# A change to a kernel

A Trainium2 kernel in Tile for eight cores. Each change is traced through the code before it is run; then its result is given, and at the end why.

## The inputs

From the reference program:

~~~python
D_MODEL = 1024
BATCH = 1
SEQ = 1024
DEPTH = 1
CHUNK = 64
SUB = 16
N_SUB = CHUNK // SUB
EPS = 1e-6
A_HEADS = 8
A_DK = 128
A_KEY = A_HEADS * A_DK
A_DV = D_MODEL // A_HEADS
B_HEADS = 4
B_KEY = D_MODEL // 2
B_DK = B_KEY // B_HEADS
B_DV = D_MODEL // B_HEADS
B_RANK = 16
B_GATE_NORM = 16.0
C_HEADS = 8
C_DK = 128
C_KEY = C_HEADS * C_DK
C_DV = D_MODEL // C_HEADS
C_CONV = 4
C_QKV = 2 * C_KEY + D_MODEL
D_FF = 4 * D_MODEL
N_BRANCH = 3
SPLITS = (A_KEY, A_KEY, D_MODEL, D_MODEL,
          B_KEY, B_KEY, D_MODEL, B_RANK, D_MODEL,
          C_QKV, C_HEADS, C_HEADS, D_MODEL,
          N_BRANCH * D_MODEL)
N_IN = 2 * A_KEY + 2 * D_MODEL + 2 * B_KEY + 2 * D_MODEL + B_RANK + C_QKV + 2 * C_HEADS + D_MODEL + N_BRANCH * D_MODEL
kernel_name = 'hybrid_hgrn2_gla_gdn_encoder'
_first_inputs = setup_float32
_narrow_inputs = setup_float32
~~~

The reference program's inputs, by name, type and shape, before any split over the cores:

~~~text
x: bfloat16 [1, 1024, 1024]
ln_mix_pre: bfloat16 [1, 1024]
ln_mix_post: bfloat16 [1, 1024]
ln_mlp_pre: bfloat16 [1, 1024]
ln_mlp_post: bfloat16 [1, 1024]
w_in: bfloat16 [1, 1024, 14368]
hgrn_lb_logits: bfloat16 [1, 1024]
gla_w_gk: bfloat16 [1, 16, 512]
gla_b_gk: bfloat16 [1, 512]
gdn_conv: bfloat16 [1, 4, 3072]
gdn_a_log: bfloat16 [1, 8]
gdn_dt_bias: bfloat16 [1, 8]
hgrn_onorm: bfloat16 [1, 128]
gla_onorm: bfloat16 [1, 256]
gdn_onorm: bfloat16 [1, 128]
w_out: bfloat16 [1, 1024, 1024]
w_up: bfloat16 [1, 1024, 4096]
w_down: bfloat16 [1, 4096, 1024]
~~~

## The kernel

This version passes the check below.

~~~python
from contextlib import ExitStack
import ml_dtypes
import numpy as np
import concourse.bass as bass
import concourse.tile as tile
from concourse import mybir
from concourse.kernels.custom_comms.mesh import (
    tile_mesh_allgather_device,
    tile_mesh_alltoall_device,
)
BF = mybir.dt.bfloat16
F32 = mybir.dt.float32
AF = mybir.ActivationFunctionType
OP = mybir.AluOpType
GROUPS = [list(range(8))]
T = 1024
D = 1024
EPS = 1e-6
NG = 8
C = 128
C_AQ, C_AF, C_AI, C_AG = 0, 1024, 2048, 3072
C_BQ, C_BK, C_BV, C_BGK, C_BG = 4096, 4608, 5120, 6144, 6160
C_CQ, C_CK, C_CV, C_CA, C_CG, C_M = 7184, 8208, 9232, 10256, 10272, 11296
def input_shard_spec():
    eight = ("core_a", "core_b", "hbm")
    return {
        "gla_w_gk": (None, None, ("core_a", "core_b")),
        "gla_b_gk": (None, ("core_a", "core_b")),
        "gdn_a_log": (None, eight),
        "gdn_dt_bias": (None, eight),
    }
def _constants():
    i = np.arange(128)
    j_, i_ = np.meshgrid(i, i, indexing="ij")
    low = j_ < i_
    def lev(s):
        return low & (j_ // (2 * s) == i_ // (2 * s)) & (j_ // s != i_ // s)
    gla = [low & (j_ // 16 != i_ // 16), lev(8), lev(4), lev(2), lev(1), j_ == i_]
    gla = np.stack(gla, 1).reshape(128, -1)
    gdn = np.stack([lev(1 << k).T for k in range(7)], 1).reshape(128, -1)
    ident = np.eye(128)
    upper = (j_ <= i_) * 1.0
    ones = np.ones((128, 128))
    cb = np.concatenate([ident, gdn, upper, ones], 1)
    cf = np.concatenate([upper, ones], 1)
    sel = np.zeros((8, 16))
    for r in range(8):
        sel[r, r] = 1
        sel[r, 8] = r % 2
        sel[r, 9] = 1 - r % 2
    return (
        cb.astype(ml_dtypes.bfloat16),
        cf.astype(np.float32),
        sel.astype(np.float32),
        gla.astype(np.uint8),
    )
def kernel(tc: tile.TileContext, ins: dict, outs: list) -> None:
    nc = tc.nc
    V, A, P, PE = nc.vector, nc.scalar, nc.gpsimd, nc.tensor
    out = outs[0]
    ins = {n: v[:] for n, v in ins.items()}
    X_AX = mybir.AxisListType.X
    x2d = ins["x"][0]
    w_in = ins["w_in"][0]
    def mm(o, lhsT, rhs, start=True, stop=True, **kw):
        return PE.matmul(o, lhsT, rhs, start=start, stop=stop, **kw)
    def flat(a):
        return a.rearrange("p g c -> p (g c)")
    def bc(a, n):
        return a.unsqueeze(2).to_broadcast([128, a.shape[1], n])
    with ExitStack() as es:
        const = es.enter_context(tc.tile_pool(name="const", bufs=1))
        keep = es.enter_context(tc.tile_pool(name="keep", bufs=1))
        np_cb, np_cf, np_sel, np_gm = _constants()
        d_cb = nc.inline_tensor(np_cb, name="cb")
        d_cf = nc.inline_tensor(np_cf, name="cf")
        d_sel = nc.inline_tensor(np_sel, name="sel")
        d_gm = nc.inline_tensor(np_gm, name="gm")
        pid = nc.sync.partition_id()
        pid_a = A.partition_id()
        es.enter_context(tc.block(schedule_with_timeline_sim=True))
        A.preload_act_table_set("natural_log_exp_and_others")
        cb = const.tile([128, np_cb.shape[1]], BF, name="cbt")
        cf = const.tile([128, np_cf.shape[1]], F32, name="cft")
        gm = const.tile([128, 6, 128], mybir.dt.uint8, name="gm")
        sel = const.tile([128, 16], F32, name="selt")
        ident = cb[:, 0:128]
        gdnm = cb[:, 128 : 128 + 896].rearrange("p (l c) -> p l c", l=7)
        upb = cb[:, 1024:1152]
        oneb = cb[:, 1152:1280]
        upf = cf[:, 0:128]
        onef = cf[:, 128:256]
        par = const.tile([128, 32], F32, name="par")
        alog = const.tile([128, 2], BF, name="alog")
        mhalf = const.tile([128, 16], F32, name="mhalf")
        P.memset(mhalf[:], -0.5)
        yG = keep.tile([128, 8, 128], BF, name="yG")
        yGB = keep.tile([128, 8, 256], BF, name="yGB")
        def rsqrt(o, ss, scale, n):
            V.tensor_scalar(out=o, in0=ss, scalar1=scale, scalar2=EPS, op0=OP.mult, op1=OP.add)
            P.tensor_tensor(out=o, in0=o, in1=mhalf[:, 0:n], op=OP.pow)
        es1 = ExitStack()
        ph = es1.enter_context(tc.tile_pool(name="ph1", bufs=1))
        rot = es1.enter_context(tc.tile_pool(name="rot", bufs=2))
        espj = ExitStack()
        pj = espj.enter_context(tc.psum_pool(name="pj", bufs=2, side="right"))
        sc = es1.enter_context(tc.psum_pool(name="sc", bufs=3))
        gl = es1.enter_context(tc.psum_pool(name="gl", bufs=2))
        ac = es1.enter_context(tc.psum_pool(name="ac", bufs=1))
        esw = ExitStack()
        pw = esw.enter_context(tc.tile_pool(name="pw", bufs=1, side="right"))
        esx = ExitStack()
        px = esx.enter_context(tc.tile_pool(name="px", bufs=1))
        rx = esx.enter_context(tc.tile_pool(name="rx", bufs=4))
        def ps_pj():
            return pj.tile([128, 512], F32, name="pj")
        def ps_sc():
            return sc.tile([128, 512], F32, name="sc")
        def ps_gl():
            return gl.tile([128, 512], F32, name="gl")
        def ps_scb():
            return sc.tile([128, 1024], BF, name="sc")
        def ps_ac():
            return ac.tile([128, 512], F32, name="ac")
        W = {}
        def wcols(c0, n, dyn):
            a = w_in[:, bass.ds(pid * 128 + c0, n)] if dyn == 1 else (
                w_in[:, bass.ds((pid // 2) * n + c0, n)] if dyn == 2 else w_in[:, c0 : c0 + n])
            return a.rearrange("(k p) c -> p k c", p=128)
        def loadw(name, cols, tag=None):
            w = pw.tile([128, 8, sum(n for _, n, _ in cols)], BF, name=f"w_{tag or name}")
            o = 0
            for c0, n, dyn in cols:
                nc.sync.dma_start(out=w[:, :, o : o + n], in_=wcols(c0, n, dyn))
                o += n
            W[name] = w
        xts = [px.tile([128, 2, D], BF, name=f"xt{i}") for i in range(4)]
        def loadx(i):
            nc.sync.dma_start(out=xts[i][:], in_=x2d[i * 256 : (i + 1) * 256, :].rearrange("(a p) d -> p a d", p=128))
        loadx(0)
        lnb = px.tile([128, D], BF, name="lnb")
        nc.scalar.dma_start(out=lnb[:], in_=ins["ln_mix_pre"].to_broadcast([128, D]))
        nc.scalar.dma_start(out=cb[:, 0:128], in_=d_cb[:, 0:128])
        loadx(1)
        loadw("ck", [(C_CK, 128, 1)])
        loadx(2)
        loadx(3)
        loadw("tok", [(C_AI, 128, 1), (C_CA, 16, 0)])
        prow = ph.tile([32, 128], BF, name="prow")
        P.memset(prow[:], 0.0)
        for r0, n, src in (
            (0, 8, ins["ln_mlp_pre"][0].rearrange("(r c) -> r c", c=128)),
            (8, 1, ins["gla_b_gk"]),
        ):
            nc.sync.dma_start(out=prow[r0 : r0 + n, :], in_=src)
        conv = ins["gdn_conv"][0]
        for t in range(3):
            nc.sync.dma_start(
                out=prow[12 + 4 * t : 16 + 4 * t, :],
                in_=conv[:, bass.ds(pid * 128 + t * 1024, 128)],
            )
        wgk = ph.tile([16, 128], BF, name="wgk")
        nc.sync.dma_start(out=wgk[:], in_=ins["gla_w_gk"][0])
        nc.sync.dma_start(out=alog[:, 0:1], in_=ins["gdn_a_log"].to_broadcast([128, 1]))
        nc.sync.dma_start(out=alog[:, 1:2], in_=ins["gdn_dt_bias"].to_broadcast([128, 1]))
        nc.sync.dma_start(
            out=sel[:],
            in_=d_sel[bass.ds(pid, 1), :].to_broadcast([128, 16]),
        )
        nc.sync.dma_start(out=cf[:], in_=d_cf[:, :])
        loadw("cv", [(C_CV, 128, 1)])
        loadw("cq", [(C_CQ, 128, 1)])
        nc.sync.dma_start(out=cb[:, 128:], in_=d_cb[:, 128:])
        loadw("tokb", [(C_BV, 256, 2), (C_BGK, 16, 0)])
        loadw("bk", [(C_BK, 128, 2)])
        loadw("bq", [(C_BQ, 128, 2)])
        nc.sync.dma_start(out=gm[:].rearrange("p l c -> p (l c)"), in_=d_gm[:, :])
        loadw("af", [(C_AF, 128, 1)], "ck")
        loadw("aq", [(C_AQ, 128, 1)], "cv")
        loadw("gb", [(C_BG, 256, 2), (C_M + 1024, 256, 2)])
        loadw("g", [(C_AG, 128, 1), (C_CG, 128, 1), (C_M, 128, 1), (C_M + 2048, 128, 1)])
        onw = const.tile([128, 512], BF, name="onw")
        for o, c, n in ((0, 128, "hgrn_onorm"), (128, 128, "gdn_onorm"), (256, 256, "gla_onorm")):
            nc.sync.dma_start(out=onw[:, o : o + c], in_=ins[n].to_broadcast([128, c]))
        hT = pw.tile([128, 8, T], BF, name="hT")
        for i in range(8):
            xi = xts[i // 2][:, i % 2, :]
            ss = rx.tile([128, 1], F32, name="ss")
            junk = px.tile([128, D], BF, name="junk")
            A.activation(out=junk[:], in_=xi, func=AF.Square, accum_out=ss[:])
            lnv = rx.tile([128, 1], F32, name="lnv")
            A.activation(out=lnv[:], in_=ss[:], func=AF.Ln, scale=1.0 / D, bias=EPS)
            rs = rx.tile([128, 1], F32, name="rs")
            A.activation(out=rs[:], in_=lnv[:], func=AF.Exp, scale=-0.5)
            h = rx.tile([128, D], BF, name="h")
            if i in (1, 4, 6):
                xl = px.tile([128, D], BF, name=f"xl{i}")
                P.tensor_tensor(out=xl[:], in0=xi, in1=lnb[:], op=OP.mult)
                V.tensor_scalar(out=h[:], in0=xl[:], scalar1=rs[:], scalar2=None, op0=OP.mult)
            else:
                V.scalar_tensor_tensor(out=h[:], in0=xi, scalar=rs[:], in1=lnb[:], op0=OP.mult, op1=OP.mult)
            pt = ps_scb()
            for d in range(8):
                PE.transpose(pt[:, d * 128 : (d + 1) * 128], h[:, d * 128 : (d + 1) * 128], ident)
            dst = hT[:, :, i * 128 : (i + 1) * 128]
            src = pt[:].rearrange("p (d t) -> p d t", d=8)
            if i % 3 == 1:
                A.copy(out=dst, in_=src)
            else:
                V.tensor_copy(out=dst, in_=src)
        hTo = pw.tile([128, 8, 512], BF, name="hTo")
        A.dma_start(out=hTo[:], in_=hT[:, :, bass.ds((pid_a % 2) * 512, 512)])
        esx.close()
        gd = es1.enter_context(tc.tile_pool(name="gd", bufs=1, reuse_waits="tile"))
        rg = es1.enter_context(tc.tile_pool(name="rg", bufs=2, reuse_waits="tile"))
        pst = ps_scb()
        PE.transpose(pst[:, 0:32], prow[:, :], cb[0:32, 0:32])
        V.tensor_copy(out=par[:], in_=pst[:, 0:32])
        dg = ph.tile([128, 12, 128], BF, name="dg")
        for j in range(12):
            V.tensor_scalar(out=dg[:, j, :], in0=ident, scalar1=par[:, 12 + j : 13 + j], scalar2=None, op0=OP.mult)
        def proj(w, half):
            p = ps_pj()
            for k in range(8):
                mm(p[:], w[:, k, :], hT[:, k, half * 512 : (half + 1) * 512], start=(k == 0), stop=(k == 7))
            return p
        def hs(h):
            return slice(h * 512, (h + 1) * 512)
        vtok = ph.tile([128, NG, 128], BF, name="vtok")
        cab = ph.tile([128, NG, 16], F32, name="cab")
        for g in range(NG):
            p = ps_pj()
            for k in range(8):
                mm(p[:, 0:144], hT[:, k, g * 128 : (g + 1) * 128], W["tok"][:, k, :], start=(k == 0), stop=(k == 7))
            A.copy(out=vtok[:, g, :], in_=p[:, 0:128])
            V.tensor_copy(out=cab[:, g, :], in_=p[:, 128:144])
        own = sel[:, 0:8].unsqueeze(1).to_broadcast([128, NG, 8])
        ca = ph.tile([128, NG], F32, name="ca")
        cbt = ph.tile([128, NG], F32, name="cbeta")
        for dst, o in ((ca, 0), (cbt, 8)):
            scr8 = rot.tile([128, NG, 8], F32, name="scr8")
            V.tensor_tensor(out=scr8[:], in0=cab[:, :, o : o + 8], in1=own, op=OP.mult)
            V.reduce_sum(out=dst[:], in_=scr8[:], axis=X_AX)
        early = []
        def act_e(**kw):
            early.append(A.activation(**kw))
        beta = ph.tile([128, NG], F32, name="beta")
        act_e(out=beta[:], in_=cbt[:], func=AF.Exp, scale=-1.0)
        V.tensor_scalar(out=beta[:], in0=beta[:], scalar1=1.0, scalar2=None, op0=OP.add)
        V.reciprocal(out=beta[:], in_=beta[:])
        la = ph.tile([128, NG], F32, name="la")
        l1 = ph.tile([128, NG], F32, name="l1")
        l2 = ph.tile([128, NG], F32, name="l2")
        ea = ph.tile([128, 1], F32, name="ea")
        A.activation(out=l1[:], in_=ca[:], func=AF.Abs, bias=alog[:, 1:2])
        V.tensor_scalar(out=l2[:], in0=ca[:], scalar1=alog[:, 1:2], scalar2=0.0, op0=OP.add, op1=OP.max)
        act_e(out=l1[:], in_=l1[:], func=AF.Exp, scale=-1.0)
        act_e(out=l1[:], in_=l1[:], func=AF.Ln, bias=1.0)
        act_e(out=ea[:], in_=alog[:, 0:1], func=AF.Exp)
        V.tensor_tensor(out=l2[:], in0=l2[:], in1=l1[:], op=OP.add)
        V.tensor_scalar(out=la[:], in0=l2[:], scalar1=ea[:], scalar2=-1.0, op0=OP.mult, op1=OP.mult)
        pb = ps_sc()
        mm(pb[:, 0:8], upf, la[:])
        mm(pb[:, 8:16], onef, la[:], skip_group_check=True)
        bt = ph.tile([128, 16], F32, name="bt")
        V.tensor_copy(out=bt[:], in_=pb[:, 0:16])
        nbt = ph.tile([128, NG], F32, name="nbt")
        V.tensor_scalar(out=nbt[:], in0=bt[:, 0:8], scalar1=-1.0, scalar2=None, op0=OP.mult)
        eb = ph.tile([128, NG], F32, name="eb")
        act_e(out=eb[:], in_=bt[:, 0:8], func=AF.Exp)
        al = ph.tile([128, NG], F32, name="al")
        act_e(out=al[:], in_=bt[:, 8:16], func=AF.Exp)
        ek = ph.tile([128, NG], F32, name="ek")
        V.tensor_tensor(out=ek[:], in0=bt[:, 8:16], in1=bt[:, 0:8], op=OP.subtract)
        act_e(out=ek[:], in_=ek[:], func=AF.Exp)
        beb = ph.tile([128, NG], F32, name="beb")
        V.tensor_tensor(out=beb[:], in0=beta[:], in1=eb[:], op=OP.mult)
        nbeta = ph.tile([128, NG], F32, name="nbeta")
        V.tensor_scalar(out=nbeta[:], in0=beta[:], scalar1=-1.0, scalar2=None, op0=OP.mult)
        ebr = gd.tile([128, NG, 128], BF, name="ebr")
        DmB = gd.tile([128, NG, 128], BF, name="DmB")
        DTB = gd.tile([128, NG, 128], BF, name="DTB")
        for hh in range(2):
            h4 = slice(hh * 4, hh * 4 + 4)
            up8 = rg.tile([128, 4, 128], F32, name="P1")
            for g4 in range(4):
                g = hh * 4 + g4
                V.tensor_scalar(out=up8[:, g4, :], in0=upf, scalar1=la[:, g : g + 1], scalar2=None, op0=OP.mult)
            pbr = ps_ac()
            mm(pbr[:], onef, flat(up8[:]))
            DT = rg.tile([128, 4, 128], F32, name="P1")
            Dm = rg.tile([128, 4, 128], F32, name="Zi")
            act_e(out=flat(ebr[:, h4, :]), in_=pbr[:], func=AF.Exp)
            for g4 in range(4):
                g = hh * 4 + g4
                V.tensor_scalar(out=DT[:, g4, :], in0=pbr[:, g4 * 128 : (g4 + 1) * 128], scalar1=nbt[:, g : g + 1], scalar2=0.0, op0=OP.add, op1=OP.min)
                V.tensor_scalar(out=Dm[:, g4, :], in0=pbr[:, g4 * 128 : (g4 + 1) * 128], scalar1=nbt[:, g : g + 1], scalar2=0.0, op0=OP.add, op1=OP.max)
            act_e(out=DTB[:, h4, :], in_=DT[:], func=AF.Exp)
            act_e(out=DmB[:, h4, :], in_=Dm[:], func=AF.Exp, scale=-1.0)
        P.tensor_tensor(out=DTB[:], in0=DTB[:], in1=upb.unsqueeze(1).to_broadcast([128, NG, 128]), op=OP.mult)
        nosync = mybir.DependencyInfo(mybir.DependencyClass.NoSync, mybir.DependencyReason.DATA)
        users = list(early)
        current = [None]
        def act_set(name):
            sw = A.preload_act_table_set(name)
            for u in users:
                tc.add_manual_dep(sw.ins, u.ins.name, nosync, reason="table set")
            users.clear()
            users.append(sw)
            current[0] = sw
        def act_s(**kw):
            i = A.activation(**kw)
            tc.add_manual_dep(i.ins, current[0].ins.name, nosync, reason="table set")
            users.append(i)
        act_set("silu_and_others")
        raw = {}
        def craw(n):
            t = gd.tile([128, T + 4], BF, name=f"raw_{n}")
            P.memset(t[:, 0:4], 0.0)
            for h in range(2):
                p = proj(W[n], h)
                A.copy(out=t[:, 4 + h * 512 : 516 + h * 512], in_=p[:])
            raw[n] = t
        craw("ck")
        craw("cv")
        ktok = gd.tile([128, NG, 128], BF, name="ktok")
        vc = gd.tile([128, NG, 128], BF, name="vc")
        qc = gd.tile([128, T], BF, name="qc")
        for n, ti, dst in (("ck", 1, ktok), ("cv", 2, vc)):
            for hh in range(2):
                p = ps_sc()
                for g4 in range(4):
                    for j in range(4):
                        o = 1 + j + (hh * 4 + g4) * 128
                        mm(p[:, g4 * 128 : (g4 + 1) * 128], raw[n][:, o : o + 128], dg[:, ti * 4 + j, :], start=(j == 0), stop=(j == 3))
                act_s(out=flat(dst[:, hh * 4 : hh * 4 + 4, :]), in_=p[:], func=AF.Silu)
        craw("cq")
        for h in range(2):
            p = ps_sc()
            for j in range(4):
                o = 1 + j + h * 512
                mm(p[:], dg[:, j, :], raw["cq"][:, o : o + 512], start=(j == 0), stop=(j == 3))
            act_s(out=qc[:, hs(h)], in_=p[:], func=AF.Silu)
        ssk = ph.tile([128, 16], F32, name="ssk")
        rk = ph.tile([128, 16], F32, name="rk")
        for hh in range(2):
            h4 = slice(hh * 4, hh * 4 + 4)
            sq = rot.tile([128, 4, 128], BF, name="Kd")
            V.tensor_tensor(out=sq[:], in0=ktok[:, h4, :], in1=ktok[:, h4, :], op=OP.mult)
            V.reduce_sum(out=ssk[:, h4], in_=sq[:], axis=X_AX)
        rsqrt(rk[:, 0:8], ssk[:, 0:8], 1.0, 8)
        ktn = gd.tile([128, NG, 128], BF, name="raw_cv")
        kn = ph.tile([128, T], BF, name="dg")
        qkT = gd.tile([128, NG, 256], BF, name="qkT")
        rhs = gd.tile([128, NG, 256], BF, name="rhs")
        LN = gd.tile([128, NG, 128], BF, name="LN")
        V.tensor_tensor(out=ktn[:], in0=ktok[:], in1=bc(rk[:, 0:8], 128), op=OP.mult)
        ptk = ps_scb()
        for g in range(NG):
            PE.transpose(ptk[:, g * 128 : (g + 1) * 128], ktn[:, g, :], ident)
        A.copy(out=kn[:], in_=ptk[:])
        for hh in range(2):
            h4 = slice(hh * 4, hh * 4 + 4)
            pk, pq = ps_sc(), ps_sc()
            for g4 in range(4):
                g = hh * 4 + g4
                cc = slice(g * 128, (g + 1) * 128)
                oc = slice(g4 * 128, (g4 + 1) * 128)
                mm(pk[:, oc], kn[:, cc], kn[:, cc])
                mm(pq[:, oc], kn[:, cc], qc[:, cc])
            for g4 in range(4):
                g = hh * 4 + g4
                V.scalar_tensor_tensor(out=LN[:, g, :], in0=pk[:, g4 * 128 : (g4 + 1) * 128], scalar=nbeta[:, g : g + 1], in1=DmB[:, g, :], op0=OP.mult, op1=OP.mult)
            V.tensor_tensor(out=qkT[:, h4, 128:256], in0=pq[:].rearrange("p (g c) -> p g c", g=4), in1=DTB[:, h4, :], op=OP.mult)
        act_set("natural_log_exp_and_others")
        vB = ph.tile([128, 4, 256], BF, name="vB")
        gkb = ph.tile([128, 4, 16], BF, name="gkb")
        for g in range(4):
            p = ps_pj()
            for k in range(8):
                mm(p[:, 0:272], hTo[:, k, g * 128 : (g + 1) * 128], W["tokb"][:, k, :], start=(k == 0), stop=(k == 7))
            A.copy(out=vB[:, g, :], in_=p[:, 0:256])
            V.tensor_copy(out=gkb[:, g, :], in_=p[:, 256:272])
        pgk = ps_scb()
        for g in range(4):
            PE.transpose(pgk[0:16, g * 128 : (g + 1) * 128], gkb[:, g, :], ident)
        gkr = gd.tile([16, 512], BF, name="uw")
        V.tensor_copy(out=gkr[:], in_=pgk[0:16, 0:512])
        fB = ph.tile([128, 512], F32, name="fB")
        p = ps_sc()
        mm(p[:], wgk[:], gkr[:])
        t1 = rg.tile([128, 512], F32, name="P1")
        A.activation(out=t1[:], in_=p[:], func=AF.Abs, bias=par[:, 8:9])
        t2 = rg.tile([128, 512], F32, name="Zi")
        V.tensor_scalar(out=t2[:], in0=p[:], scalar1=par[:, 8:9], scalar2=0.0, op0=OP.add, op1=OP.min)
        act_s(out=t1[:], in_=t1[:], func=AF.Exp, scale=-1.0)
        act_s(out=t1[:], in_=t1[:], func=AF.Ln, bias=1.0)
        V.tensor_tensor(out=t2[:], in0=t2[:], in1=t1[:], op=OP.subtract)
        act_s(out=fB[:], in_=t2[:], func=AF.Exp, scale=1.0 / 16.0)
        kB = ph.tile([128, 512], BF, name="kB")
        qB = ph.tile([128, 512], BF, name="qB")
        for w, dst in (("bk", kB), ("bq", qB)):
            p = ps_pj()
            for k in range(8):
                mm(p[:], W[w][:, k, :], hTo[:, k, :], start=(k == 0), stop=(k == 7))
            A.copy(out=dst[:], in_=p[:])
        act_set("silu_and_others")
        fA = ph.tile([128, T], F32, name="fA")
        kA = ph.tile([128, T], BF, name="kA")
        qA = ph.tile([128, T], BF, name="qA")
        for h in range(2):
            p = proj(W["af"], h)
            th = rot.tile([128, 512], F32, name="th")
            act_s(out=th[:], in_=p[:], func=AF.Tanh, scale=0.5)
            V.tensor_scalar(out=fA[:, hs(h)], in0=th[:], scalar1=0.5, scalar2=0.5, op0=OP.mult, op1=OP.add)
            V.tensor_scalar(out=kA[:, hs(h)], in0=th[:], scalar1=-0.5, scalar2=0.5, op0=OP.mult, op1=OP.add)
            p = proj(W["aq"], h)
            act_s(out=qA[:, hs(h)], in_=p[:], func=AF.Silu)
        LV = (1, 2, 4, 8, 16, 32, 64)
        sets = []
        for u in range(2):
            Qz, Kz = {}, {}
            for s in LV:
                Qz[s] = ph.tile([128, 512], BF, name=f"Q{s}_{u}")
                P.memset(Qz[s][:].rearrange("p (n h s) -> p n h s", h=2, s=s)[:, :, 0, :], 0.0)
                if s > 1:
                    Kz[s] = ph.tile([128, 512], BF, name=f"K{s}_{u}")
                    P.memset(Kz[s][:].rearrange("p (n h s) -> p n h s", h=2, s=s)[:, :, 1, :], 0.0)
            sets.append((Qz, Kz))
        def gla_levels(hh, q, k, f, u, qe, ke):
            Q, K = sets[u][0], sets[u][1]
            sl = hs(hh)
            Pf = f[:, sl]
            X = rot.tile([128, 512], F32, name="Xs")
            for s in LV:
                nb = 512 // (2 * s)
                def v4(a):
                    return a.rearrange("p (n h s) -> p n h s", h=2, s=s)
                qe.tensor_tensor(out=v4(Q[s][:])[:, :, 1, :], in0=v4(q[:, sl])[:, :, 1, :], in1=v4(Pf)[:, :, 1, :], op=OP.mult)
                if s == 1:
                    P.memset(v4(X[:])[:, :, 1, :], 1.0)
                    P.tensor_copy(out=v4(X[:])[:, :, 0, :], in_=v4(Pf)[:, :, 1, :])
                    P.tensor_tensor(out=v4(Pf)[:, :, 1, :], in0=v4(Pf)[:, :, 1, :], in1=v4(Pf)[:, :, 0, :], op=OP.mult)
                else:
                    ke.tensor_tensor(out=v4(K[s][:])[:, :, 0, :], in0=v4(k[:, sl])[:, :, 0, :], in1=v4(X[:])[:, :, 0, :], op=OP.mult)
                    P.tensor_tensor(
                        out=v4(X[:])[:, :, 0, :], in0=v4(X[:])[:, :, 0, :],
                        in1=v4(Pf)[:, :, 1, s - 1 : s].to_broadcast([128, nb, s]), op=OP.mult)
                    P.tensor_tensor(
                        out=v4(Pf)[:, :, 1, :], in0=v4(Pf)[:, :, 1, :],
                        in1=v4(Pf)[:, :, 0, s - 1 : s].to_broadcast([128, nb, s]), op=OP.mult)
            Qe = rot.tile([128, 512], BF, name="Qe")
            V.tensor_tensor(out=Qe[:], in0=q[:, sl], in1=Pf, op=OP.mult)
            Kd = rot.tile([128, 512], BF, name="Kd")
            V.tensor_tensor(out=Kd[:], in0=k[:, sl], in1=X[:], op=OP.mult)
            return Qe, Kd
        def gla_scores(hh, q, k, f, u, Qe, Kd, states, output):
            Q, K = sets[u][0], sets[u][1]
            sl = hs(hh)
            dec = f[:, sl].rearrange("p (g c) -> p g c", c=C)
            pt = gl.tile([128, 1024], BF, name="gl")
            for g4 in range(4):
                PE.transpose(pt[:, g4 * 128 : (g4 + 1) * 128], Kd[:, g4 * 128 : (g4 + 1) * 128], ident)
            kdt = rot.tile([128, 4, 128], BF, name="kdt")
            A.copy(out=flat(kdt[:]), in_=pt[:, 0:512])
            states(hh, kdt, dec)
            At = rot.tile([128, 4, 128], BF, name="At")
            P.memset(At[:], 0.0)
            kw = dict(skip_group_check=True)
            for l, s in enumerate((16, 8, 4, 2, 1, 0)):
                t = ps_gl()
                kl = k[:, sl] if s <= 1 else K[s]
                ql = q[:, sl] if s == 0 else Q[s]
                for g4 in range(4):
                    c0 = g4 * 128
                    cc = slice(c0, c0 + 128)
                    mm(t[:, cc], kl[:, cc], ql[:, cc], **kw)
                    if s == 16:
                        mm(t[0:32, c0 + 32 : c0 + 64], K[32][:, c0 : c0 + 32], Q[32][:, c0 + 32 : c0 + 64], **kw)
                        mm(t[64:96, c0 + 96 : c0 + 128], K[32][:, c0 + 64 : c0 + 96], Q[32][:, c0 + 96 : c0 + 128], **kw)
                        mm(t[0:64, c0 + 64 : c0 + 128], K[64][:, c0 : c0 + 64], Q[64][:, c0 + 64 : c0 + 128], **kw)
                V.copy_predicated(out=At[:], mask=gm[:, l : l + 1, :].to_broadcast([128, 4, 128]), data=t[:].rearrange("p (g c) -> p g c", g=4))
            output(hh, Qe, At)
        def states_A(hh, kdt, dec):
            ph_ = ps_gl()
            n4 = 4 if hh == 0 else 3
            for g4 in range(n4):
                mm(ph_[:, g4 * 128 : (g4 + 1) * 128], kdt[:, g4, :], vtok[:, hh * 4 + g4, :])
            for g4 in range(n4):
                g = hh * 4 + g4
                V.scalar_tensor_tensor(
                    out=SA[:, g + 1, :], in0=SA[:, g, :], scalar=dec[:, g4, C - 1 : C],
                    in1=ph_[:, g4 * 128 : (g4 + 1) * 128], op0=OP.mult, op1=OP.add)
        def output_A(hh, Qe, At):
            po = ps_ac()
            for g4 in range(4):
                cc = slice(g4 * 128, (g4 + 1) * 128)
                mm(po[:, cc], Qe[:, cc], SA[:, hh * 4 + g4, :], start=True, stop=False)
                mm(po[:, cc], At[:, g4, :], vtok[:, hh * 4 + g4, :], start=False, stop=True)
            evac_o(po, hh, o_raw["A"], ss_o["A"])
        def states_B(hh, kdt, dec):
            cd = ph.tile([128, 4], F32, name="cd")
            V.tensor_copy(out=cd[:, 0:1], in_=sel[:, 8:9])
            for g in range(3):
                V.tensor_tensor(out=cd[:, g + 1 : g + 2], in0=cd[:, g : g + 1], in1=dec[:, g, C - 1 : C], op=OP.mult)
            for g2 in range(2):
                ph_ = ps_gl()
                for u in range(2):
                    mm(ph_[:, u * 256 : (u + 1) * 256], kdt[:, g2 * 2 + u, :], vB[:, g2 * 2 + u, :])
                for u in range(2):
                    g = g2 * 2 + u
                    V.scalar_tensor_tensor(
                        out=SB[:, g + 1, :], in0=SB[:, g, :], scalar=dec[:, g, C - 1 : C],
                        in1=ph_[:, u * 256 : (u + 1) * 256], op0=OP.mult, op1=OP.add)
            ends = ph.tile([128, 8, 256], BF, name="ends")
            tile_mesh_allgather_device(tc, ends[:], SB[:, 4, :], "R p f -> S p R f", replica_groups=GROUPS)
            S0 = ph.tile([128, 256], BF, name="S0")
            nc.sync.dma_start(out=S0[:], in_=ends[:, bass.ds((pid // 2) * 2, 1), :].rearrange("p a f -> p (a f)"))
            for g in range(4):
                V.scalar_tensor_tensor(out=SB[:, g, :], in0=S0[:], scalar=cd[:, g : g + 1], in1=SB[:, g, :], op0=OP.mult, op1=OP.add)
        def output_B(hh, Qe, At):
            for g2 in range(2):
                po = ps_ac()
                for u in range(2):
                    g = g2 * 2 + u
                    cc = slice(g * 128, (g + 1) * 128)
                    oc = slice(u * 256, (u + 1) * 256)
                    mm(po[:, oc], Qe[:, cc], SB[:, g, :], start=True, stop=False)
                    mm(po[:, oc], At[:, g, :], vB[:, g, :], start=False, stop=True)
                A.copy(out=flat(oB[:, g2 * 2 : g2 * 2 + 2, :]), in_=po[:])
                for u in range(2):
                    junk = rot.tile([128, 256], BF, name="jo")
                    A.activation(out=junk[:], in_=po[:, u * 256 : (u + 1) * 256], func=AF.Square, accum_out=ssB[:, g2 * 2 + u : g2 * 2 + u + 1])
        def evac_o(po, hh, o_raw, ss):
            A.copy(out=flat(o_raw[:, hh * 4 : hh * 4 + 4, :]), in_=po[:])
            for g4 in range(4):
                junk = rot.tile([128, 128], BF, name="jo")
                A.activation(out=junk[:], in_=po[:, g4 * 128 : (g4 + 1) * 128], func=AF.Square, accum_out=ss[:, hh * 4 + g4 : hh * 4 + g4 + 1])
        o_raw = {n: ph.tile([128, NG, 128], BF, name=f"o_{n}") for n in "AC"}
        ss_o = {n: ph.tile([128, NG], F32, name=f"ss_{n}") for n in "AC"}
        oB = ph.tile([128, 4, 256], BF, name="o_B")
        ssB = ph.tile([128, 4], F32, name="ssB")
        SA = ph.tile([128, NG, 128], BF, name="S_A")
        P.memset(SA[:, 0, :], 0.0)
        SB = ph.tile([128, 5, 256], BF, name="S_B")
        P.memset(SB[:, 0, :], 0.0)
        V.tensor_scalar(out=onw[:], in0=onw[:], scalar1=0.5, scalar2=None, op0=OP.mult)
        Gt = ph.tile([128, NG, 256], BF, name="Gt")
        GtB = ph.tile([128, 4, 256], BF, name="GtB")
        def gate_any(h_, w, dst, onorm):
            p = ps_pj()
            for k in range(8):
                mm(p[:], h_[:, k, :], w[:, k, :], start=(k == 0), stop=(k == 7))
            s1 = rot.tile([128, 256], BF, name="s1")
            act_s(out=s1[:], in_=p[:, 0:256], func=AF.Silu)
            t1 = rot.tile([128, 256], BF, name="t1")
            act_s(out=t1[:], in_=p[:, 256:512], func=AF.Tanh, scale=0.5)
            V.scalar_tensor_tensor(out=t1[:], in0=t1[:], scalar=1.0, in1=s1[:], op0=OP.add, op1=OP.mult)
            V.tensor_tensor(out=dst, in0=t1[:], in1=onorm, op=OP.mult)
        def gate(g):
            gate_any(hT[:, :, g * 128 : (g + 1) * 128], W["g"], Gt[:, g, :], onw[:, 0:256])
        def gate_B(g):
            gate_any(hTo[:, :, g * 128 : (g + 1) * 128], W["gb"], GtB[:, g, :], onw[:, 256:512])
        qd = gd.tile([128, T], BF, name="raw_ck")
        gla_scores(0, qB, kB, fB, 0, *gla_levels(0, qB, kB, fB, 0, V, V), states_B, output_B)
        lv0 = gla_levels(0, qA, kA, fA, 1, P, P)
        Xi = Zi = None
        for li in range(7):
            Lo = rg.tile([128, NG, 128], BF, name="Lo")
            P1 = rg.tile([128, NG, 128], BF, name="P1")
            last = li == 6
            Zn = rg.tile([128, NG, 128], BF, name="Zi") if li else None
            Xn = None if last else rg.tile([128, NG, 128], BF, name="Xi")
            for hh in range(2):
                h4 = slice(hh * 4, hh * 4 + 4)
                idb = ident.unsqueeze(1).to_broadcast([128, 4, 128])
                V.tensor_tensor(out=Lo[:, h4, :], in0=LN[:, h4, :], in1=gdnm[:, li : li + 1, :].to_broadcast([128, 4, 128]), op=OP.mult)
                pp = ps_sc()
                for g4 in range(4):
                    g = hh * 4 + g4
                    mm(pp[:, g4 * 128 : (g4 + 1) * 128], Lo[:, g, :], ident if li == 0 else Zi[:, g, :])
                V.tensor_tensor(out=P1[:, h4, :], in0=pp[:].rearrange("p (g c) -> p g c", g=4), in1=idb, op=OP.add)
                if li == 0:
                    V.tensor_tensor(out=Xn[:, h4, :], in0=Lo[:, h4, :], in1=idb, op=OP.add)
                    continue
                pz = ps_sc()
                for g4 in range(4):
                    g = hh * 4 + g4
                    mm(pz[:, g4 * 128 : (g4 + 1) * 128], Xi[:, g, :], P1[:, g, :])
                A.copy(out=flat(Zn[:, h4, :]), in_=pz[:])
                if not last:
                    pxx = ps_sc()
                    for g4 in range(4):
                        g = hh * 4 + g4
                        mm(pxx[:, g4 * 128 : (g4 + 1) * 128], P1[:, g, :], Xi[:, g, :])
                    A.copy(out=flat(Xn[:, h4, :]), in_=pxx[:])
            Xi, Zi = Xn, (P1 if li == 0 else Zn)
            gate_B(li) if li < 4 else gate(li - 4)
        rB = ph.tile([128, 4], F32, name="rB")
        rsqrt(rB[:], ssB[:], 1.0 / (128 * 256), 4)
        V.tensor_scalar(out=rB[:], in0=rB[:], scalar1=128 ** -0.5, scalar2=None, op0=OP.mult)
        ptb = ps_scb()
        for g in range(4):
            yb = rot.tile([128, 256], BF, name="yB")
            V.scalar_tensor_tensor(out=yb[:], in0=oB[:, g, :], scalar=rB[:, g : g + 1], in1=GtB[:, g, :], op0=OP.mult, op1=OP.mult)
            for j in range(2):
                PE.transpose(ptb[:, g * 256 + j * 128 : g * 256 + (j + 1) * 128], yb[:, j * 128 : (j + 1) * 128], ident)
        yTB = ph.tile([128, 8, 256], BF, name="ends")
        for half in range(2):
            A.activation(out=flat(yTB[:, half * 4 : half * 4 + 4, :]), in_=ptb[:], func=AF.Copy, scale=sel[:, 9 - half : 10 - half])
        tile_mesh_alltoall_device(tc, yGB[:], yTB[:], replica_groups=GROUPS)
        lv1 = gla_levels(1, qA, kA, fA, 0, V, P)
        gla_scores(0, qA, kA, fA, 1, *lv0, states_A, output_A)
        psq = ps_sc()
        for hh in range(2):
            sq = rot.tile([128, 4, 128], BF, name="Kd")
            A.activation(out=flat(sq[:]), in_=qc[:, hs(hh)], func=AF.Square)
            for g4 in range(4):
                mm(psq[:, hh * 4 + g4 : hh * 4 + g4 + 1], sq[:, g4, :], oneb[:, 0:1], skip_group_check=True)
        V.tensor_copy(out=ssk[:, 8:16], in_=psq[:, 0:8])
        rsqrt(rk[:, 8:16], ssk[:, 8:16], 1.0, 8)
        V.tensor_tensor(out=rhs[:, :, 128:256], in0=ktn[:], in1=bc(beb[:], 128), op=OP.mult)
        P.tensor_tensor(out=rhs[:, :, 0:128], in0=vc[:], in1=bc(beta[:], 128), op=OP.mult)
        P.tensor_tensor(out=qkT[:, :, 0:128], in0=ktn[:], in1=bc(ek[:], 128), op=OP.mult)
        P.tensor_tensor(out=qd[:], in0=qc[:], in1=flat(ebr[:]), op=OP.mult)
        uw = gd.tile([128, NG, 256], BF, name="uw")
        for g2 in range(4):
            p = ps_sc()
            for u in range(2):
                g = g2 * 2 + u
                mm(p[:, u * 256 : (u + 1) * 256], Zi[:, g, :], rhs[:, g, :])
            A.copy(out=flat(uw[:, g2 * 2 : g2 * 2 + 2, :]), in_=p[:])
        GT = gd.tile([128, NG, 128], BF, name="ktok")
        QeC = gd.tile([128, NG, 128], BF, name="LN")
        for g2 in range(4):
            p = ps_sc()
            for u in range(2):
                g = g2 * 2 + u
                mm(p[:, u * 256 : (u + 1) * 256], uw[:, g, 128:256], qkT[:, g, :])
            for u in range(2):
                g = g2 * 2 + u
                V.scalar_tensor_tensor(out=GT[:, g, :], in0=ident, scalar=al[:, g : g + 1], in1=p[:, u * 256 : u * 256 + 128], op0=OP.mult, op1=OP.subtract)
                V.tensor_tensor(out=QeC[:, g, :], in0=qd[:, g * 128 : (g + 1) * 128], in1=p[:, u * 256 + 128 : u * 256 + 256], op=OP.subtract)
        SC = gd.tile([128, NG, 128], BF, name="raw_cq")
        P.memset(SC[:, 0, :], 0.0)
        for hh in range(2):
            for g4 in range(4):
                g = hh * 4 + g4
                if g == NG - 1:
                    continue
                p = ps_sc()
                mm(p[:, 0:128], qkT[:, g, 0:128], uw[:, g, 0:128], start=True, stop=(g == 0))
                if g > 0:
                    mm(p[:, 0:128], GT[:, g, :], SC[:, g, :], start=False, stop=True)
                A.copy(out=SC[:, g + 1, :], in_=p[:, 0:128])
            po = ps_ac()
            for g4 in range(4):
                g = hh * 4 + g4
                oc = slice(g4 * 128, (g4 + 1) * 128)
                mm(po[:, oc], QeC[:, g, :], SC[:, g, :], start=True, stop=False)
                mm(po[:, oc], qkT[:, g, 128:256], uw[:, g, 0:128], start=False, stop=True)
            evac_o(po, hh, o_raw["C"], ss_o["C"])
        gla_scores(1, qA, kA, fA, 0, *lv1, states_A, output_A)
        for g in range(3, 8):
            gate(g)
        esw.close()
        espj.close()
        big = es.enter_context(tc.psum_pool(name="big", bufs=1, side="right", reuse_waits="tile"))
        pre = es.enter_context(tc.tile_pool(name="pre", bufs=1, side="right", reuse_waits="tile"))
        x_own = pre.tile([128, D], BF, name="x_own")
        bc_mix = pre.tile([128, D], BF, name="bc_mix")
        bc_mlp = pre.tile([128, D], BF, name="bc_mlp")
        wout = pre.tile([128, 8, D], BF, name="wout")
        nc.sync.dma_start(out=wout[:], in_=ins["w_out"][0].rearrange("(k p) c -> p k c", p=128))
        nc.sync.dma_start(out=x_own[:], in_=x2d[bass.ds(pid * 128, 128), :])
        nc.sync.dma_start(out=bc_mix[:], in_=ins["ln_mix_post"].to_broadcast([128, D]))
        nc.sync.dma_start(out=bc_mlp[:], in_=ins["ln_mlp_post"].to_broadcast([128, D]))
        wups = []
        def load_up(pool, f):
            w = pool.tile([128, 8, 512], BF, name=f"wup{f}")
            nc.sync.dma_start(out=w[:], in_=ins["w_up"][0][:, f * 512 : (f + 1) * 512].rearrange("(k p) c -> p k c", p=128))
            wups.append(w)
        for f in range(3):
            load_up(pre, f)
        pm = [big.tile([128, 512], F32, name=f"pm{h}") for h in range(2)]
        yB2 = ph.tile([128, 8, 128], BF, name="o_B")
        yv = yGB[:].rearrange("p (h u) (j t) -> p h u j t", u=2, j=2)
        V.tensor_tensor(out=yB2[:].rearrange("p (h j) t -> p h j t", j=2), in0=yv[:, :, 0], in1=yv[:, :, 1], op=OP.add)
        for h in range(2):
            for k in range(8):
                mm(pm[h][:], yB2[:, k, :], wout[:, k, h * 512 : (h + 1) * 512], start=(k == 0), stop=False)
        yT = ph.tile([128, 8, 128], BF, name="GtB")
        rA = ph.tile([128, NG], F32, name="rA")
        rC = ph.tile([128, NG], F32, name="rC")
        s2 = ph.tile([128, NG], F32, name="s2")
        sC = ph.tile([128, NG], F32, name="sC")
        V.tensor_scalar(out=sC[:], in0=rk[:, 8:16], scalar1=128 ** -0.5, scalar2=None, op0=OP.mult)
        V.tensor_tensor(out=s2[:], in0=sC[:], in1=sC[:], op=OP.mult)
        for hh in range(2):
            h4 = slice(hh * 4, hh * 4 + 4)
            rsqrt(rA[:, h4], ss_o["A"][:, h4], 1.0 / 128, 4)
            V.tensor_tensor(out=rC[:, h4], in0=ss_o["C"][:, h4], in1=s2[:, h4], op=OP.mult)
            rsqrt(rC[:, h4], rC[:, h4], 1.0 / 128, 4)
            V.tensor_tensor(out=rC[:, h4], in0=rC[:, h4], in1=sC[:, h4], op=OP.mult)
            pt = ps_sc()
            for g4 in range(4):
                g = hh * 4 + g4
                for n, r, gi in (("C", rC, 1), ("A", rA, 0)):
                    yb = rot.tile([128, 128], BF, name=f"y{n}", bufs=4)
                    V.scalar_tensor_tensor(out=yb[:], in0=o_raw[n][:, g, :], scalar=r[:, g : g + 1], in1=Gt[:, g, gi * 128 : (gi + 1) * 128], op0=OP.mult, op1=OP.mult)
                    mm(pt[:, g4 * 128 : (g4 + 1) * 128], yb[:], ident, start=(n == "C"), stop=(n == "A"))
            A.copy(out=flat(yT[:, h4, :]), in_=pt[:])
        tile_mesh_alltoall_device(tc, yG[:], yT[:], replica_groups=GROUPS)
        warm = ps_ac()
        for _ in range(10):
            mm(warm[:], yT[:, 7, :], wout[:, 0, 0:512])
        es1.close()
        p2 = es.enter_context(tc.tile_pool(name="ph2", bufs=1, reuse_waits="tile"))
        r2 = es.enter_context(tc.tile_pool(name="rot2", bufs=2, reuse_waits="tile"))
        upp = es.enter_context(tc.psum_pool(name="upp", bufs=4))
        upd = es.enter_context(tc.psum_pool(name="upd", bufs=1))
        mark = p2.tile([1, 16], BF, name="mark")
        got = nc.sync.dma_start(out=mark[:], in_=yG[0:1, 0, 0:16])
        wdn = p2.tile([128, 32, D], BF, name="wdn")
        with tc.issue_after(got.ins):
            for f in range(3, 8):
                load_up(p2, f)
            for k in range(8):
                nc.sync.dma_start(out=wdn[:, k * 4 : (k + 1) * 4, :], in_=ins["w_down"][0][k * 512 : (k + 1) * 512, :].rearrange("(k p) c -> p k c", p=128))
        def halves(h):
            return slice(h * 512, (h + 1) * 512)
        def sumsq(src, dst):
            junk = r2.tile([128, 512], BF, name="junk2")
            A.activation(out=junk[:], in_=src, func=AF.Square, accum_out=dst)
        ssm = p2.tile([128, 2], F32, name="ssm")
        pw = p2.tile([128, D], F32, name="pw")
        for h in range(2):
            for k in range(8):
                mm(pm[h][:], yG[:, k, :], wout[:, k, halves(h)], start=False, stop=(k == 7))
            sumsq(pm[h][:], ssm[:, h : h + 1])
            V.tensor_tensor(out=pw[:, halves(h)], in0=pm[h][:], in1=bc_mix[:, halves(h)], op=OP.mult)
        rs = p2.tile([128, 1], F32, name="rs_mix")
        V.tensor_tensor(out=rs[:], in0=ssm[:, 0:1], in1=ssm[:, 1:2], op=OP.add)
        rsqrt(rs[:], rs[:], 1.0 / D, 1)
        x1b = p2.tile([128, D], BF, name="x1b")
        x1 = p2.tile([128, D], F32, name="x1")
        h2T = p2.tile([128, 8, 128], BF, name="h2T")
        for h in range(2):
            V.scalar_tensor_tensor(out=x1b[:, halves(h)], in0=pw[:, halves(h)], scalar=rs[:], in1=x_own[:, halves(h)], op0=OP.mult, op1=OP.add)
            pt = upp.tile([128, 1024], BF, name="up")
            for d in range(4):
                PE.transpose(pt[:, d * 128 : (d + 1) * 128], x1b[:, (h * 4 + d) * 128 : (h * 4 + d + 1) * 128], ident)
            for d in range(4):
                dd = h * 4 + d
                A.activation(out=h2T[:, dd, :], in_=pt[:, d * 128 : (d + 1) * 128], func=AF.Copy, scale=par[:, dd : dd + 1])
        for h in range(2):
            V.scalar_tensor_tensor(out=x1[:, halves(h)], in0=pw[:, halves(h)], scalar=rs[:], in1=x_own[:, halves(h)], op0=OP.mult, op1=OP.add)
        ssx = p2.tile([128, 2], F32, name="ssx")
        rr = p2.tile([128, 1], F32, name="rr")
        rr2 = p2.tile([128, 1], F32, name="rr2")
        uT = p2.tile([128, 32, 128], BF, name="uT")
        for f4 in range(8):
            pu = upp.tile([128, 512], F32, name="up")
            for u in range(4):
                for k in range(8):
                    mm(pu[:, u * 128 : (u + 1) * 128], wups[f4][:, k, u * 128 : (u + 1) * 128], h2T[:, k, :], start=(k == 0), stop=(k == 7))
            rl = r2.tile([128, 512], BF, name="rl")
            V.tensor_scalar(out=rl[:], in0=pu[:], scalar1=0.0, scalar2=None, op0=OP.max)
            A.activation(out=flat(uT[:, f4 * 4 : f4 * 4 + 4, :]), in_=rl[:], func=AF.Square)
            if f4 == 0:
                for h in range(2):
                    sumsq(x1[:, halves(h)], ssx[:, h : h + 1])
                V.tensor_tensor(out=rr[:], in0=ssx[:, 0:1], in1=ssx[:, 1:2], op=OP.add)
                V.tensor_scalar(out=rr[:], in0=rr[:], scalar1=1.0 / D, scalar2=EPS, op0=OP.mult, op1=OP.add)
                V.reciprocal(out=rr[:], in_=rr[:])
                V.tensor_tensor(out=rr2[:], in0=rr[:], in1=rr[:], op=OP.mult)
                V.tensor_scalar(out=rr2[:], in0=rr2[:], scalar1=1.0 / D, scalar2=None, op0=OP.mult)
        pd = [upd.tile([128, 512], F32, name=f"pd{h}") for h in range(2)]
        order = [(k, h) for k in range(24) for h in range(2)] + [(k, h) for h in range(2) for k in range(24, 32)]
        for k, h in order:
            mm(pd[h][:], uT[:, k, :], wdn[:, k, halves(h)], start=(k == 0), stop=(k == 31))
        ssd = p2.tile([128, 2], F32, name="ssd")
        pw = p2.tile([128, D], F32, name="pw")
        for h in range(2):
            sumsq(pd[h][:], ssd[:, h : h + 1])
            V.tensor_tensor(out=pw[:, halves(h)], in0=pd[h][:], in1=bc_mlp[:, halves(h)], op=OP.mult)
        sd = p2.tile([128, 1], F32, name="sd")
        V.tensor_tensor(out=sd[:], in0=ssd[:, 0:1], in1=ssd[:, 1:2], op=OP.add)
        V.tensor_scalar(out=sd[:], in0=sd[:], scalar1=rr2[:], scalar2=EPS, op0=OP.mult, op1=OP.add)
        P.tensor_tensor(out=sd[:], in0=sd[:], in1=mhalf[:, 0:1], op=OP.pow)
        P.tensor_tensor(out=sd[:], in0=sd[:], in1=rr[:], op=OP.mult)
        mine = p2.tile([128, 2, 512], BF, name="mine")
        every = p2.tile([128, 2, 8, 512], BF, name="every")
        for h in range(2):
            V.scalar_tensor_tensor(out=mine[:, h, :], in0=pw[:, halves(h)], scalar=sd[:], in1=x1[:, halves(h)], op0=OP.mult, op1=OP.add)
        with tc.collective(replica_groups=GROUPS, shared_outs=[every[:]], sems=2) as cc:
            for h in range(2):
                cc.remote_dma_broadcast_einops(every[:, h], mine[:, h, :], remote_sem=cc.sems[h], repeat="R p f -> S p R f")
            for h in range(2):
                cc.wait_inc(cc.sems[h], 16, acquire=[every[:, h]])
        for h in range(2):
            nc.sync.dma_start(out=out[0][:, halves(h)].rearrange("(r p) f -> p r f", p=128), in_=every[:, h])
~~~

## The check

Each version is built for the chip and then run in the instruction-level simulator with its race detector on. The run must end, and the outputs must be finite and agree with the reference within bounds. A version can fail by a data race, a semaphore race, a deadlock, NaN or inf, wrong values, a read of memory that it has not written, or a refusal by the build. The simulator fills memory that was never written with NaN and refuses most reads of bytes that still belong to an earlier tile. Tile gives a tile its slot at its first write; tiles of one tag take their slots in the order in which the code first writes them, while other ready work may be reordered; a deadlock over slots is found when the kernel is built.

## Change 1, to the kernel above

~~~diff
--- before.py
+++ after.py
@@ -596,6 +596,14 @@
                     A.copy(out=flat(Xn[:, h4, :]), in_=pxx[:])
             Xi, Zi = Xn, (P1 if li == 0 else Zn)
             gate_B(li) if li < 4 else gate(li - 4)
+        psq = ps_sc()
+        for hh in range(2):
+            sq = rot.tile([128, 4, 128], BF, name="Kd")
+            A.activation(out=flat(sq[:]), in_=qc[:, hs(hh)], func=AF.Square)
+            for g4 in range(4):
+                mm(psq[:, hh * 4 + g4 : hh * 4 + g4 + 1], sq[:, g4, :], oneb[:, 0:1], skip_group_check=True)
+        V.tensor_copy(out=ssk[:, 8:16], in_=psq[:, 0:8])
+        rsqrt(rk[:, 8:16], ssk[:, 8:16], 1.0, 8)
         rB = ph.tile([128, 4], F32, name="rB")
         rsqrt(rB[:], ssB[:], 1.0 / (128 * 256), 4)
         V.tensor_scalar(out=rB[:], in0=rB[:], scalar1=128 ** -0.5, scalar2=None, op0=OP.mult)
@@ -611,14 +619,6 @@
         tile_mesh_alltoall_device(tc, yGB[:], yTB[:], replica_groups=GROUPS)
         lv1 = gla_levels(1, qA, kA, fA, 0, V, P)
         gla_scores(0, qA, kA, fA, 1, *lv0, states_A, output_A)
-        psq = ps_sc()
-        for hh in range(2):
-            sq = rot.tile([128, 4, 128], BF, name="Kd")
-            A.activation(out=flat(sq[:]), in_=qc[:, hs(hh)], func=AF.Square)
-            for g4 in range(4):
-                mm(psq[:, hh * 4 + g4 : hh * 4 + g4 + 1], sq[:, g4, :], oneb[:, 0:1], skip_group_check=True)
-        V.tensor_copy(out=ssk[:, 8:16], in_=psq[:, 0:8])
-        rsqrt(rk[:, 8:16], ssk[:, 8:16], 1.0, 8)
         V.tensor_tensor(out=rhs[:, :, 128:256], in0=ktn[:], in1=bc(beb[:], 128), op=OP.mult)
         P.tensor_tensor(out=rhs[:, :, 0:128], in0=vc[:], in1=bc(beta[:], 128), op=OP.mult)
         P.tensor_tensor(out=qkT[:, :, 0:128], in0=ktn[:], in1=bc(ek[:], 128), op=OP.mult)
@@ -661,8 +661,6 @@
                 mm(po[:, oc], qkT[:, g, 128:256], uw[:, g, 0:128], start=False, stop=True)
             evac_o(po, hh, o_raw["C"], ss_o["C"])
         gla_scores(1, qA, kA, fA, 0, *lv1, states_A, output_A)
-        for g in range(3, 8):
-            gate(g)
         esw.close()
         espj.close()
         big = es.enter_context(tc.psum_pool(name="big", bufs=1, side="right", reuse_waits="tile"))
@@ -686,9 +684,6 @@
         yB2 = ph.tile([128, 8, 128], BF, name="o_B")
         yv = yGB[:].rearrange("p (h u) (j t) -> p h u j t", u=2, j=2)
         V.tensor_tensor(out=yB2[:].rearrange("p (h j) t -> p h j t", j=2), in0=yv[:, :, 0], in1=yv[:, :, 1], op=OP.add)
-        for h in range(2):
-            for k in range(8):
-                mm(pm[h][:], yB2[:, k, :], wout[:, k, h * 512 : (h + 1) * 512], start=(k == 0), stop=False)
         yT = ph.tile([128, 8, 128], BF, name="GtB")
         rA = ph.tile([128, NG], F32, name="rA")
         rC = ph.tile([128, NG], F32, name="rC")
@@ -711,9 +706,9 @@
                     mm(pt[:, g4 * 128 : (g4 + 1) * 128], yb[:], ident, start=(n == "C"), stop=(n == "A"))
             A.copy(out=flat(yT[:, h4, :]), in_=pt[:])
         tile_mesh_alltoall_device(tc, yG[:], yT[:], replica_groups=GROUPS)
-        warm = ps_ac()
-        for _ in range(10):
-            mm(warm[:], yT[:, 7, :], wout[:, 0, 0:512])
+        for h in range(2):
+            for k in range(8):
+                mm(pm[h][:], yB2[:, k, :], wout[:, k, h * 512 : (h + 1) * 512], start=(k == 0), stop=False)
         es1.close()
         p2 = es.enter_context(tc.tile_pool(name="ph2", bufs=1, reuse_waits="tile"))
         r2 = es.enter_context(tc.tile_pool(name="rot2", bufs=2, reuse_waits="tile"))
~~~

### Trace

1. The hunks in order.
 - Hunk 1 adds the `psq` block before `rB`. It touches one `sc` slot, two `Kd` tiles, `ssk[:, 8:16]` and `rk[:, 8:16]`.
 - Hunk 2 removes the same block after `gla_scores(0, qA, ...)`.
 - Hunk 3 removes `for g in range(3, 8): gate(g)`, which touches `Gt`, `pj`, `s1` and `t1`.
 - Hunk 4 removes the 16 matmuls of `yB2` into `pm[0]` and `pm[1]` before `yT`.
 - Hunk 5 removes the `warm` tile and its ten matmuls, and puts the 16 `pm` matmuls after the second all-to-all.

2. Hunks 1 and 2, slots of tag `Kd` (`rot`, bufs=2). Does `sq` block on a tile read later? The two `ktok` squares finish early. The B levels then take slot a, `lv0` takes b and `sq` hh=0 takes a; `sq` hh=1 and `lv1` each take a slot that is free by then. The B tile's readers are the transposes in the B call, earlier in code. The second `sq` needs the first `sq` or `lv0`'s Kd released, and the readers of `lv0`'s Kd, `PE.transpose(pt[...], Kd[...], ident)` in `gla_scores(0, qA, ...)`, stand later in code. Those transposes need only `lv0`'s Kd, `ident` and a `gl` slot. The `gl` predecessors belong to the B scores. Neither `sq`, `psq` nor `lv1` feeds them, so they can be scheduled ahead. No cycle closes.

3. Does `psq` holding one of three `sc` slots block that chain? `psq` is released by `V.tensor_copy(out=ssk[:, 8:16], in_=psq[:, 0:8])`, after hh=1. The transposes write `gl`, not `sc`, and `ptb` and the later `sc` tiles have other slots or follow. `lv1`'s Kd then waits only on the four hh=0 matmuls. This closes.

4. Data of the moved block: `qc` is filled by the Silu loop long before and nothing overwrites it; `oneb` was loaded with `cb[:, 128:]`. The eight single-column matmuls write `psq` columns 0 to 7, all read afterwards. Each is a complete product, so clearing accumulation bits across the bank loses no partial sum; the Trainium skill's PSUM page says the clear touches bits, not data. `P.tensor_tensor` with `pow` uses SBUF only. `rk[:, 8:16]` is next read for `sC`. Sound.

5. Hunk 3: who writes `Gt` now? `Gt` is `[128, 8, 256]`, under its own name in `ph`. Its only writer is `gate_any` through `gate(g)`, with destination `Gt[:, g, :]`. The remaining call is `gate_B(li) if li < 4 else gate(li - 4)`. With li=0 to 3 it writes `GtB[:, 0..3]`; li=4 writes `Gt[:, 0]`, li=5 writes `Gt[:, 1]`, and li=6, the last trip, writes `Gt[:, 2]`. Groups 3 to 7 have no writer, and no added line calls `gate`.

6. Are those groups read? The tail reads `in1=Gt[:, g, gi * 128 : (gi + 1) * 128]` for g = hh*4+g4. At hh=0, g4=0 to 2 the groups are written. At g4=3, g=3, `n == "C"` reads `Gt[:, 3, 128:256]` and `n == "A"` reads `Gt[:, 3, 0:128]`, both unwritten. At hh=1, g=4 to 7 all read unwritten bytes. No condition skips them.

7. Could those bytes hold something finite? `Gt` has one tile of its tag, in a bufs=1 pool opened before `px` and kept open until `es1.close()`. No printed line gives its bytes to another tile first. The simulator's fill is NaN there, and the multiply would carry it through `yb`, `pt`, `yT` and the all-to-all into `pm`.

8. Hunk 4 and 5: `yB2` is in `ph`, still open at the new place, and is written by its V add from `yGB`. `pm` still gets `start=(k == 0)` before the later `start=False` matmuls, with the same 16 operands. Dropping `warm` removes only a result nobody reads, plus one `ac` slot use. These close.

9. Weighing: the Kd rotation was the riskiest of the sound moves, and independent transposes close it. The missing gates are certain on every schedule: the first faulty access is the `yb` product at g=3, a read of never-written bytes. NaN downstream is only its consequence. The forecast is failure by an unwritten read, with a NaN report as the nearest alternative.

Verdict before the run: it reads memory that it has not written, or goes out of bounds (chance of passing: 2 in 100).

### Result

The version read memory that it had not written, or went out of bounds.

~~~text
concourse.bass_interp.WorkerFailure: Worker process crashed during simulation: 1 (exit code 1), 2 (exit code 1), 3 (exit code 1), 4 (exit code 1), 5 (exit code 1), 6 (exit code 1), 7 (exit code 1), 8 (exit code 1)
Worker 1 raised RuntimeError: Attempt to read data for sbuf tensor Gt_971 (id: 169) accessed memory that's uninitialized
(The other workers' errors are in this exception's `raised`, and on stderr.)
~~~

## Trying a fix

Steps 5 and 6 found this fault. The message's sbuf tensor `Gt_971` is the tile `Gt`: with the loop `for g in range(3, 8)` removed, groups 3 to 7 are read by the `yb` product but never written. A repair can restore the five `gate(g)` calls before `esw.close()` frees `hT` and `W["g"]`.

~~~diff
--- before.py
+++ after.py
@@ -662,4 +662,6 @@
             evac_o(po, hh, o_raw["C"], ss_o["C"])
         gla_scores(1, qA, kA, fA, 0, *lv1, states_A, output_A)
+        for g in range(3, 8):
+            gate(g)
         esw.close()
         espj.close()
~~~

The five calls write `Gt[:, 3]` to `Gt[:, 7]`, so every group that the tail reads has a writer, at the place the passing kernel used. No tile or space is added. What remains is risk from the moves that this fault could hide: the `psq` block's turn in the `Kd` rotation, and the `pm` matmuls, now behind the second all-to-all but still before `es1.close()` and before the accumulating `yG` matmuls. Both appear sound, so a pass is likely. Chance of passing: 85 in 100.

The patched version passed the check.

The run confirms that the restored loop gives the tail's reads of groups 3 to 7 their values; the patched version was not run on a chip. It cures the fault, undoing only hunk 3. The forecast's "No tile or space is added" is half false: against the failing version each `gate(g)` makes a `pj`, an `s1` and a `t1` tile, in slots that exist. No run tested one moved block without the other.

## Why change 1 failed

The rule is the check's: a version can fail by a read of memory that it has not written, as here. Before the change, `for g in range(3, 8):` with `gate(g)` wrote the five groups while `W["g"]` and `hT` were still open.

On a chip the output would be wrong too (not run): the code would multiply five groups by whatever bytes lie there and send the products through the all-to-all into the output.

The trace in hindsight. The forecast was right. Steps 5 and 6 decided it, and both hold. Step 9 names the first faulty access as the product at g = 3; that is the first in code order, but the message names only the tensor, so the run does not confirm which read came first. The spread that step 7 describes did not occur in the run, which stopped at the read. The patched version keeps the moved `psq` block, the moved `pm` matmuls and the removal of `warm`, and it passed with them together, which agrees with steps 2, 4 and 8, and with step 3's finding that the chain closes, for the simulator. Step 3's "waits only on the four hh=0 matmuls" is too narrow: tiles of one tag are first written in code order, so `lv1`'s `Kd` also comes after the first write of the second `sq`, which waits for the first `sq`'s matmuls or for the transposes of `lv0`'s `Kd`. Those transposes wait for neither, so no cycle closes.

To carry over. When a diff deletes a loop that fills a tile, list the group indices the remaining calls write and compare them with the indices every later read of that tile uses.
